# A change to a kernel

A Trainium2 kernel in raw Bass. Each change is traced through the code before it is run; then its result is given, and at the end why.

## The inputs

From the reference program:

~~~python
D_MODEL = 1024
BATCH = 1
SEQ = 512
DEPTH = 2
DEC_BATCH = 8
DEC_SEQ = 1
PAST_LEN = 256
PAGE_SIZE = 128
GROUP_W = D_MODEL // 4
HEAD_DIM = 64
N_HEADS_A = GROUP_W // HEAD_DIM
N_KV_HEADS = N_HEADS_A
N_IDX_HEADS = 8
IDX_DIM = 32
TOPK_MAX = 256
Q_BLOCK = 128
ROPE_THETA = 500000.0
B_W = GROUP_W
B_CONV = 3
C_W = GROUP_W
C_CONV = 31
D_HEAD_DIM = 64
D_HEADS = GROUP_W // D_HEAD_DIM
D_W = D_HEADS * D_HEAD_DIM
D_GROUPS = 2
D_STATE = 128
D_CONV = 4
D_XBC = D_W + 2 * D_GROUPS * D_STATE
SSD_CHUNK = 128
A_W = N_HEADS_A * HEAD_DIM
KV_W = N_KV_HEADS * HEAD_DIM
MIX_W = A_W + B_W + C_W + D_W
IN_SIZES = (A_W, KV_W, KV_W, N_IDX_HEADS * IDX_DIM, IDX_DIM, N_IDX_HEADS, B_W, B_W, B_W, 2 * C_W, D_W, D_XBC, D_HEADS)
IN_W = sum(IN_SIZES)
D_FF = -(-8 * D_MODEL // (3 * 256)) * 256
RMS_EPS = 1e-6
LN_EPS = 1e-5
kernel_name = 'hybrid_dsa_conv_ssd_decoder_step'
~~~

The reference program's inputs, by name, type and shape:

~~~text
x_prompt: float32 [1, 512, 1024]
x_sample: float32 [8, 1, 1024]
cache_k: float32 [2, 20, 128, 4, 64]
cache_v: float32 [2, 20, 128, 4, 64]
cache_kidx: float32 [2, 20, 128, 32]
page_table: int32 [8, 2]
state_bconv: float32 [2, 8, 2, 256]
state_cconv: float32 [2, 8, 30, 256]
state_dconv: float32 [2, 8, 3, 768]
state_ssm: float32 [2, 8, 4, 64, 128]
w_in: float32 [2, 1024, 3372]
w_out: float32 [2, 1024, 1024]
g_pre_mix: float32 [2, 1024]
g_post_mix: float32 [2, 1024]
g_pre_ffn: float32 [2, 1024]
g_post_ffn: float32 [2, 1024]
bconv_w: float32 [2, 3, 256]
cconv_w: float32 [2, 31, 256]
cconv_b: float32 [2, 256]
cln_g: float32 [2, 256]
cln_b: float32 [2, 256]
dconv_w: float32 [2, 4, 768]
dconv_b: float32 [2, 768]
dt_bias: float32 [2, 4]
a_log: float32 [2, 4]
d_skip: float32 [2, 4]
d_norm: float32 [2, 256]
ffn_gate: float32 [2, 1024, 2816]
ffn_up: float32 [2, 1024, 2816]
ffn_down: float32 [2, 2816, 1024]
~~~

## The kernel

This version passes the check below. Parts that the changes do not touch are left out, as marked.

~~~python
from contextlib import ExitStack
import numpy as np
import concourse.bass as bass
from concourse import mybir
F32 = mybir.dt.float32
F32R = mybir.dt.float32r
I32 = mybir.dt.int32
ALU = mybir.AluOpType
ACT = mybir.ActivationFunctionType
AX = mybir.AxisListType
P = 128
D_MODEL, SEQ, DEPTH, NS, PAST, PAGE = 1024, 512, 2, 8, 256, 128
HEADS, HD, IH, ID = 4, 64, 8, 32
# ... lines 14 to 18 left out
W = 256
T = SEQ + NS
HALF = T // 2
QUARTER = T // 4
KC = D_MODEL // P
FFC = D_FF // P
QT = SEQ // P
# ... lines 26 to 32 left out
SLAB = KC * W
# ... lines 34 to 52 left out
def shape_constants():
# ... lines 54 to 67 left out
    for rot, tail in ((HD // 4, ""), (ID // 4, "_i")):
        half = rot // 2
        inv = np.float32(THETA) ** (-np.arange(half, dtype=np.float32) * np.float32(2.0) / np.float32(rot))
        for pos, d in ((np.arange(SEQ).reshape(QT, P).T, ""), (np.full((P, 1), PAST), "d")):
# ... lines 72 to 79 left out
def hybrid_decoder(nc, d, out):
# ... lines 81 to 91 left out
    def sem(name):
        sems.append(ctx.enter_context(nc.semaphore(name)))
        return sems[-1]
    with ctx:
# ... lines 96 to 121 left out
        tw_hi = [over(f"tw_hi{i}", *at, [P, KC, W]) for i, at in enumerate((("ring", 2 * SLAB), ("hid", 2 * SLAB)))]
        tw_lo = [over(f"tw_lo{i}", *at, [P, KC, W]) for i, at in enumerate((("ring", 3 * SLAB), ("hid", 3 * SLAB)))]
# ... lines 124 to 144 left out
        slab_raw = [view(ring[:, i, :], 0, KC, W) for i in range(2)]
# ... lines 146 to 149 left out
        turned = view(arena, 3744, 7, SEQ)
        score = view(arena, 7328, 3, SEQ)
        tok_qi = view(arena, 8864, QT, W)
        rect = view(arena, 8864, 2, SEQ)
        prob_t = view(arena, 9888, 2, SEQ)
# ... lines 155 to 159 left out
        read_c = view(arena, 0, HEADS, SEQ)
        decay = view(arena, 3744, 4 * QT, P)
        ecs = view(arena, 5792, HEADS, SEQ)
# ... lines 163 to 171 left out
        dc = view(side, 0, 6, T)
# ... lines 173 to 192 left out
        pool_tmp = [arena[:, 10928:11440], sb("pool_tmp", [P, SEQ])[:, :]]
# ... lines 194 to 227 left out
        with nc.Block() as block:
            @block.sync
            def _(sp):
                sp.dma_start(x8, d["x_sample"].rearrange("b s f -> (b s) f")).then_inc(sample_in, 16)
                sp.dma_start(cst[:, :], d["constants"]).then_inc(const_in, 16)
                for t in range(QT):
                    sp.dma_start(x_rows[:, t, :], d["x_prompt"][0, t * P:(t + 1) * P, :]).then_inc(rows_in, 16)
                sp.dma_start(pages[:, :], d["page_table"].rearrange("(o b) g -> o (b g)", o=1)).then_inc(pages_in, 16)
                for l in range(DEPTH):
                    for rows, tile in zip((ROWS_A, ROWS_B), rows_of[l]):
                        at = 0
                        for name, n in rows:
# ... lines 240 to 242 left out
                            sp.dma_start(tile[at:at + n, :], src).then_inc(params_in, 16)
                            at += n
                sp.wait_ge(pages_in, 16)
# ... lines 246 to 268 left out
                last.then_inc(x_summed, 1)
                pe.wait_ge(x_summed, 1)
            @block.scalar
            def _(act):
                for k in range(KC):
                    act.wait_ge(x_copied, k + 2)
                    act.activation(x_squares[:, k, :], x[:, k, :], ACT.Square).then_inc(x_squared, 1)
            @block.vector
            def _(dve):
                dve.wait_ge(x8_turned, 1)
                dve.tensor_copy(x[:, :, SEQ:T], view(PS[:, 7, :], 0, KC, NS)).then_inc(x_copied, 1)
                for c in range(KC):
                    dve.wait_ge(x_turned, c + 1)
                    dve.tensor_copy(x[:, c, 0:SEQ], bank(c)).then_inc(x_copied, 1)
                for l in range(DEPTH):
                    dve.wait_ge(params_turned, l + 1)
                    dve.tensor_copy(all_par[:, l, :], bank(2 + l)[:, 0:NA_ROWS + NB_ROWS]).then_inc(x_copied, 1)
                dve.wait_ge(x_copied, KC + 1 + DEPTH)
        nc.all_engine_barrier()
        kv_stored, stored, state_copied = sem("kv_stored"), sem("stored"), sem("state_copied")
        tails_stored, ssm_in = sem("tails_stored"), sem("ssm_in")
        N_KV, N_STATES, N_TAILS, N_SSM = 6, 3, 6, 2
        first_layer_sem = len(sems)
        scalars_in, states_in = sem("scalars_in"), sem("states_in")
        k_cache_in, v_cache_in, ki_cache_in = sem("k_cache_in"), sem("v_cache_in"), sem("ki_cache_in")
        slab_in = [sem(f"slab_in{i}") for i in range(2)]
        slab_hi, slab_lo = sem("slab_hi"), sem("slab_lo")
        tile_in = [sem(f"tile_in{i}") for i in range(4)]
        tile_hi, tile_lo = sem("tile_hi"), sem("tile_lo")
        m_scaled_ready, m_hi_ready, m_lo_ready = sem("m_scaled_ready"), sem("m_hi_ready"), sem("m_lo_ready")
        params_ready = sem("params_ready")
        states_turned, states_ready = sem("states_turned"), sem("states_ready")
        rstd_ready, rstd_spread = sem("rstd_ready"), sem("rstd_spread")
        squares_ready, sums_ready, root_ready = sem("squares_ready"), sem("sums_ready"), sem("root_ready")
        x_updated, added = sem("x_updated"), sem("added")
        tok_summed, tok_ready = sem("tok_summed"), sem("tok_ready")
        rope_done, turn_done, turned_ready = sem("rope_done"), sem("turn_done"), sem("turned_ready")
        rows_spread, rows_used = sem("rows_spread"), sem("rows_used")
        feat_summed, feat_ready = sem("feat_summed"), sem("feat_ready")
        dec_pe, dec_dve, dec_max, dec_exp, dec_out = (sem("dec_pe"), sem("dec_dve"), sem("dec_max"), sem("dec_exp"),
                                                      sem("dec_out"))
        idx_summed, idx_rect, idx_added, chosen = sem("idx_summed"), sem("idx_rect"), sem("idx_added"), sem("chosen")
        logits_summed, logits_masked, exp_done, prob_ready = (sem("logits_summed"), sem("logits_masked"),
                                                              sem("exp_done"), sem("prob_ready"))
        prob_turned, prob_t_ready, mixed, mixed_out = (sem("prob_turned"), sem("prob_t_ready"), sem("mixed"),
                                                       sem("mixed_out"))
        vec, pool_step, conv_c_done, conv_c_started = sem("vec"), sem("pool_step"), sem("conv_c_done"), sem("conv_c_started")
        conv_d_done, conv_d_act, segments, dec_rows = (sem("conv_d_done"), sem("conv_d_act"), sem("segments"),
                                                       sem("dec_rows"))
        dt_pe, dt_exp, dt_low, dt_dve = sem("dt_pe"), sem("dt_exp"), sem("dt_low"), sem("dt_dve")
        dt_w_in = sem("dt_w_in")
        ssd_pe, ssd_act, ssd_dve = sem("ssd_pe"), sem("ssd_act"), sem("ssd_dve")
# ... lines 321 to 333 left out
        hidden_made, hidden_hi, hidden_lo = sem("hidden_made"), sem("hidden_hi"), sem("hidden_lo")
        y_lo_early = sem("y_lo_early")
        y_hi_ready, y_lo_ready = sem("y_hi_ready"), sem("y_lo_ready")
        down_part, down_ready = sem("down_part"), sem("down_ready")
        last_layer_sem = len(sems)
        FEAT_SLABS = [6, 7, 8, 4, 3, 5, 2, 0, 1]
        N_TOK = 5
        GU0 = KC
        DN0 = GU0 + 2 * FFC
        DOWN_PARTS = [(0, 6), (6, 6), (12, 5), (17, 5)]
        feat_tiles = []
        for s in FEAT_SLABS:
            for c in range(2):
                feat_tiles.append((s, c))
        FEAT_AT = {sc: i for i, sc in enumerate(feat_tiles)}
        def feat_count(*chunks):
            return 1 + max(FEAT_AT[(c // 2, c % 2)] for c in chunks)
        CONV_C_EARLY = 5
        STEPS = [(blk, h) for blk in range(QT) for h in range(HEADS)]
        IDX = [(blk, h) for blk in range(1, QT) for h in range(IH)]
        with nc.Fori(0, DEPTH) as layer:
            with nc.Block() as block:
                @block.sync
# ... lines 357 to 364 stand in the diff
                    for n in range(2):
                        slab(n, W)
                    per = 4 * (C_CONV - 1)
                    for half in range(2):
                        sp.dma_start(rows_cc[0:per, half, :], row(d["state_cconv"], l)[:, 4 * half:4 * half + 4]
                                     .rearrange("o b t c -> (o b t) c")).then_inc(states_in, 16)
                    sp.dma_start(rows_cb[0:2 * NS, :], row(d["state_bconv"], l)
                                 .rearrange("o b t c -> (o b t) c")).then_inc(states_in, 16)
                    sp.dma_start(rows_cd[0:3 * NS, :], row(d["state_dconv"], l)
                                 .rearrange("o b t c -> (o b t) c")).then_inc(states_in, 16)
                    sp.dma_start(d_skip4[0:HEADS, :], row(d["d_skip"], l).rearrange("o h -> h o")).then_inc(scalars_in, 16)
                    for name, at in (("dt_bias", 0), ("a_log", HEADS)):
                        sp.dma_start(head_row[:, at:at + HEADS], row(d[name], l)).then_inc(scalars_in, 16)
                    for n in range(2, 4):
                        slab(n, W)
                    for i in range(2 * NS):
                        page = sp.value_load(pages[0:1, i:i + 1], min_val=0, max_val=d["cache_k"].shape[1] - 1)
                        for name, dst, s in (("cache_kidx", ki_cache, ki_cache_in), ("cache_k", k_cache, k_cache_in),
                                             ("cache_v", v_cache, v_cache_in)):
                            src = row(d[name], l)[:, bass.ds(page, 1)]
                            src = src.rearrange("o g r c -> r (o g c)") if src.ndim == 4 else \
                                src.rearrange("o g r h c -> r (o g h c)")
                            sp.dma_start(dst[:, i, :], src).then_inc(s, 16)
                    slab(4, ID + IH)
# ... lines 389 to 395 stand in the diff
                    for j in range(KC):
                        if j < 4:
                            sp.wait_ge(tile_lo, len(feat_tiles) - 3 + j)
                        else:
                            sp.wait_ge(part_lo, j - 3)
                        sp.dma_start(raw[j % 4], cols("w_out", j * P, P)).then_inc(raw_in[j % 4], 16)
                    def gate_up(j, col):
                        src = row(d["ffn_up" if j % 2 else "ffn_gate"], l)\
                            .rearrange("o (k p) n -> p (o k) n", p=P)[:, :, bass.ds(col, P)]
                        sp.dma_start(raw[j], src).then_inc(raw_in[j], 16)
                    with sp.Fori(0, FFC // 2) as i:
                        for j in range(4):
                            sp.wait_ge(part_lo, i * 4 + (GU0 + j - 3))
                            gate_up(j, i * (2 * P) + (j // 2) * P)
                    def down(q, col):
                        k, n = DOWN_PARTS[q]
                        src = row(d["ffn_down"], l).rearrange("o (k p) n -> p (o k) n", p=P)[:, k:k + n, bass.ds(col, P)]
                        sp.dma_start(raw[q][:, 0:n, :], src).then_inc(raw_in[q], 16)
                    with sp.Fori(0, KC) as m:
                        for q in range(4):
                            sp.wait_ge(part_lo, m * 4 + (DN0 + q - 3))
                            down(q, m * P)
                @block.tensor
                def _(pe):
# ... lines 420 to 442 left out
                                    ins = pe.matmul(to[:, h, :], w[:, k - base, :], a[k][:, h * HALF:(h + 1) * HALF],
                                                    start=(begin and w is whi and a is a_hi), stop=(end and w is wlo))
                        return ins
                    spread_rstd(pair(0), 1)
                    g = 0
                    for s in range(N_TOK):
                        w = W if s < 4 else ID + IH
                        if s == 2:
                            pe.wait_ge(m_lo_ready, KC)
                            pe.wait_ge(states_in, 64)
                            per = 4 * (C_CONV - 1)
                            for c in range(2):
                                for half in range(2):
                                    at = (2 * c + half) * per
                                    pe.transpose(bank(0)[:, at:at + per], rows_cc[0:per, half, c * P:(c + 1) * P],
                                                 ident[0:per, 0:per])
                                pe.transpose(bank(1)[:, c * 16:(c + 1) * 16], rows_cb[0:16, c * P:(c + 1) * P], ident[0:16, 0:16])
                            for c in range(6):
                                last = pe.transpose(bank(1)[:, 32 + c * 24:32 + (c + 1) * 24], rows_cd[0:24, c * P:(c + 1) * P],
                                                    ident[0:24, 0:24])
                            pe.wait_ge(scalars_in, 48)
                            pe.matmul(bank(1)[:, 256:256 + 2 * HEADS], ones[0:1, :], head_row[:, :], start=True, stop=True)\
# ... lines 465 to 471 stand in the diff
                            to = bank(2 + g % 6)[0:m, 0:w]
                            if g >= 6:
                                pe.wait_ge(tok_ready, g - 5)
# ... lines 475 to 480 stand in the diff
                                last = pe.matmul(to, lo_k, hi[:, k, :], start=False, stop=(k == KC - 1))
                            last.then_inc(tok_summed, 1)
                            g += 1
                    pe.wait_ge(tok_ready, g)
                    pe.wait_ge(states_ready, 4)
                    for j, (src, c, need) in enumerate(((tok_q, 0, 1), (tok_q, 1, 1), (tok_k, 0, 2), (tok_k, 1, 2),
                                                        (tok_qi, 0, 3), (tok_qi, 1, 3), (ki_four, 0, 4))):
                        pe.wait_ge(rope_done, need)
                        if j == 0:
                            pe.wait_ge(root_ready, 1)
                        flat = src.rearrange("p t a b -> p t (a b)") if src.ndim == 4 else src
                        for t in range(QT):
                            last = pe.transpose(bank(j)[:, t * P:(t + 1) * P], flat[:, t, c * P:(c + 1) * P], ident)
                        last.then_inc(turn_done, 1)
                    feat_i = [0]
                    def feature_tile():
                        i = feat_i[0]
                        if i >= 2:
                            pe.wait_ge(feat_ready, i - 1)
                        pe.wait_ge(tile_lo, i + 1)
                        last = split_product(pair(i % 2), i, chunks(u_hi), m_lo, range(KC), True, True)
                        last.then_inc(feat_summed, 1)
# ... lines 503 to 618 left out
                    for gr in range(2):
                        for c in range(QT):
                            last = pe.matmul(bank(4 + gr)[:, c * P:(c + 1) * P], dc[:, 2 + gr, c * P:(c + 1) * P],
                                             dc[:, 4 + gr, c * P:(c + 1) * P], start=True, stop=True)
                    last.then_inc(ssd_pe, 1)
                    pe.wait_ge(dt_dve, 3)
                    for c in range(QT):
                        to = bank(6 + c % 2)
                        if c >= 2:
                            pe.wait_ge(ssd_act, c - 1 + HEADS)
                        for q in range(4):
                            last = pe.transpose(to[:, q * P:(q + 1) * P], dc[:, q, c * P:(c + 1) * P], ident)
                        last.then_inc(ssd_pe, 1)
                    pe.wait_ge(ssd_act, HEADS + QT)
                    for c in range(QT):
                        pe.wait_ge(ssd_dve, c + 1)
                        if c >= 2:
                            pe.wait_ge(state_dve, c - 1)
                        for h in range(HEADS):
                            gr = h // 2
                            last = pe.matmul(bank(6 + c % 2)[:, h * HD:(h + 1) * HD],
                                             xb_tok[:, c, W + gr * P:W + (gr + 1) * P],
                                             xw[:, c, h * HD:(h + 1) * HD], start=True, stop=True)
# ... lines 642 to 647 stand in the diff
                            r = HD * (h % 2)
                            to = bank(2 + h // 2)[r:r + HD, c * P:(c + 1) * P]
                            last = pe.matmul(to, xb_tok[:, c, h * HD:(h + 1) * HD], decay[:, h * QT + c, :],
                                             start=True, stop=(c == 0))
                            if c >= 1:
                                last = pe.matmul(to, h_t[:, h, :], read_c[:, h, c * P:(c + 1) * P], start=False, stop=True)
                        last.then_inc(state_pe, 1)
                    pe.wait_ge(state_dve, QT)
                    for c in range(2):
                        last = pe.transpose(bank(6)[:, c * P:(c + 1) * P],
                                            h_t.rearrange("p h c -> p (h c)")[:, c * P:(c + 1) * P], ident)
                    last.then_inc(state_pe, 1)
                    for q in range(4):
                        last = pe.transpose(bank(4)[0:NS, q * P:(q + 1) * P], dc[:, 2 + q, SEQ:T], ident)
                    last.then_inc(decd_pe, 1)
                    pe.wait_ge(decd_dve, 1)
                    for b in range(NS):
                        if b == 1:
                            pe.wait_ge(cln_dve, 1)
                            pe.wait_ge(conv_c_done, 2)
                            for k in range(2):
                                for h in range(2):
                                    last = pe.matmul(pair(0)[:, h, :], ones, feat[:, GG + k, h * HALF:(h + 1) * HALF],
# ... lines 671 to 719 left out
                    hidden_product(0, 0, 1, up_summed)
                    hidden_product(0, 1, 0, gate_summed)
                    hidden_product(0, 1, 1, up_summed)
                    with pe.Fori(1, FFC // 2) as i:
                        for c in range(2):
                            for q, summed in ((0, gate_summed), (1, up_summed)):
                                hidden_product(i, c, q, summed)
                    pe.wait_ge(hidden_lo, FFC)
                    with pe.Fori(0, KC // 2) as i:
                        for c in range(2):
                            pe.wait_ge(down_ready, i * 4 + (2 * c + 2))
                            for q, (k, n) in enumerate(DOWN_PARTS):
                                pe.wait_ge(part_lo, i * 8 + (DN0 + 4 * c + q + 1))
                                split_product(pair(c), q, chunks(hid_hi, FFC), chunks(hid_lo, FFC), range(k, k + n), q == 0, q == 3, k)\
                                    .then_inc(down_part, 1)
                    sum_added(pair(2), ffn_squares, 2 * (KC - 2), down_ready, 2 * KC + 4)
                    spread_rstd(pair(2), 6)
                    sum_squares(pair(0), squares_ready, KC)
                @block.scalar
                def _(act):
                    def root_of(n, sums, scale, eps):
                        if n:
# ... lines 742 to 750 stand in the diff
                            act.wait_ge(tok_summed, (QT + 1) * (s - 1))
# ... lines 752 to 759 stand in the diff
                    g = 0
                    act.wait_ge(dt_dve, 1)
                    for s in range(N_TOK):
                        w = W if s < 4 else ID + IH
                        for t in range(QT + 1):
                            act.wait_ge(tok_summed, g + 1)
                            if t < QT:
                                to = (tok_q, tok_k, tok_v, tok_qi, kiw)[s][:, t, :]
                            else:
                                to = tok8[:, s * W:s * W + w]
                            if s == 4:
                                m = to.shape[0]
                                act.copy(dt_v[0:m, t * HEADS:(t + 1) * HEADS], bank(2 + g % 6)[0:m, w:w + HEADS])
                            act.copy(to, bank(2 + g % 6)[0:to.shape[0], 0:w]).then_inc(tok_ready, 1)
                            g += 1
                        if s + 2 < N_TOK:
                            slab_upper(s + 2)
                    def tile_upper(f):
                        act.wait_ge(tile_in[(f + 2) % 4], 16 * ((f + 2) // 4 + (f % 4 < 2)))
                        act.wait_ge(*((tok_summed, g) if f < 2 else (feat_summed, f - 1)))
                        act.copy(w_hi[f % 2][:, :, :], raw[(f + 2) % 4]).then_inc(tile_hi, 1)
                    tile_upper(0)
                    tile_upper(1)
                    for j in range(7):
                        act.wait_ge(turn_done, j + 1)
                        act.copy(turned[:, j, :], bank(j)).then_inc(turned_ready, 1)
# ... lines 786 to 805 left out
                    for hp in range(2):
                        o = bank(4 + hp)[:, 0:32].rearrange("p (b h) -> p b h", h=HEADS)
                        for q in range(2):
                            act.copy(ya8[HD * q:HD * (q + 1), hp, :], o[HD * q:HD * (q + 1), :, 2 * hp + q])\
# ... lines 810 to 819 left out
                    for c in range(6):
                        act.activation(dc[:, c, :], dc[:, c, :], ACT.Silu).then_inc(conv_d_act, 1)
                    act.wait_ge(tails_turned, 1)
                    act.copy(tail_b[0:10, :], bank(0)[0:10, 0:W]).then_inc(tails_ready, 1)
                    act.copy(tail_c[0:38, :], bank(0)[0:38, W:2 * W]).then_inc(tails_ready, 1)
                    act.copy(tail_d[0:11, 0:512], bank(1)[0:11, :]).then_inc(tails_ready, 1)
                    act.copy(tail_d[0:11, 512:768], bank(2)[0:11, 0:W]).then_inc(tails_ready, 1)
                    def upper(part, free, value, turn, n=KC):
                        act.wait_ge(raw_in[part % 4], turn)
                        act.wait_ge(free, value)
                        act.copy(w_hi[part % 2][:, 0:n, :], raw[part % 4][:, 0:n, :]).then_inc(part_hi, 1)
                    for n in range(2):
                        upper(n, feat_summed, len(feat_tiles), 16)
                    def y_upper(k, source):
                        act.copy(u_hi[:, k:k + 2, :], source).then_inc(y_hi_ready, 1)
                    for j in range(len(STEPS) + 1):
# ... lines 836 to 842 left out
                        if j >= 1:
# ... lines 844 to 849 left out
                            act.copy(prob_t[:, i % 2, 0:keys], bank(6)[:, 0:keys]).then_inc(prob_t_ready, 1)
                            if h == HEADS - 1:
                                act.wait_ge(mixed, i + 1)
                                act.copy(ya[:, :, blk * P:(blk + 1) * P],
                                         view(PS[:, 7, :], (blk % 2) * W, 2, P)).then_inc(mixed_out, 1)
                    for h in range(HEADS):
                        act.wait_ge(dt_pe, 2 + h)
                        act.activation(ecs[:, h, :], bank(h), ACT.Exp).then_inc(ssd_act, 1)
# ... lines 858 to 861 left out
                    for c in range(QT):
                        act.wait_ge(ssd_pe, 2 + c)
                        act.copy(xb_tok[:, c, :], bank(6 + c % 2)).then_inc(ssd_act, 1)
# ... lines 865 to 868 left out
                    act.copy(ya[:, :, SEQ:T], ya8[:, :, :]).then_inc(dec_out, 1)
# ... lines 870 to 895 left out
                    for m in range(KC):
                        act.wait_ge(out_summed, m + 1)
                        upper(m + 2, out_summed, m + 1, 16 * ((m + 2) // 4 + 1))
                        act.copy(halves(mix[:, m, :]), pair(OUT_PAIR[m % 4])).then_inc(out_ready, 1)
# ... lines 900 to 905 left out
                    for k in range(KC):
                        act.wait_ge(u_scaled, k + 1)
                        act.copy(u_hi[:, k, :], scaled[:, k, :]).then_inc(u_hi_ready, 1)
                    act.wait_ge(stored, layer * (16 * N_SSM) + 16 * N_SSM)
                    def hidden_tile(i, c, next_n):
# ... lines 911 to 916 left out
                        act.copy(hid_hi[:, bass.ds(i * 2 + c, 1), :], hid_f[:, c:c + 1, :]).then_inc(hidden_hi, 1)
# ... lines 918 to 922 left out
                    act.sem_inc(down_ready, 4)
                    def down_tile(i, c, parts):
# ... lines 925 to 929 left out
                        act.copy(u[:, bass.ds(i * 2 + c, 1), :].rearrange("p o (h n) -> p (o h) n", h=2), pair(c))\
# ... lines 931 to 943 left out
                def _(dve):
                    made = [0]
                    def step(ins):
                        ins.then_inc(vec, 1)
                        made[0] += 1
                    def settle():
                        dve.wait_ge(vec, made[0])
# ... lines 951 to 953 left out
                    def normalise(n, gain, to, made_sem, hi_sem, lo_sem, lower):
                        reciprocal_root(root_ready, n + 1)
                        dve.wait_ge(rstd_spread, {0: 1, 2: 5}[n])
                        for k in range(KC + 2):
# ... lines 958 to 960 left out
                            if k >= 2:
                                dve.wait_ge(hi_sem, k - 1)
                                dve.tensor_tensor(lower[k - 2], to[:, k - 2, :], u_hi[:, k - 2, :].bitcast(F32),
                                                  ALU.subtract).then_inc(lo_sem, 1)
# ... lines 965 to 968 left out
                    def rope(v, heads, rot, tables, p, blocks):
                        half = rot // 2
# ... lines 971 to 974 left out
                        full, part = [p, blocks, heads, rot], [p, blocks, heads, half]
                        for t in range(blocks):
                            step(dve.tensor_tensor(a[:, t], v[:, t], tabs[0][:, t].broadcast_to([p, heads, rot]), ALU.mult))
                            step(dve.tensor_tensor(b[:, t, :, 0:half], v[:, t, :, half:rot],
                                                   tabs[1][:, t].broadcast_to([p, heads, half]), ALU.mult))
                            step(dve.tensor_tensor(b[:, t, :, half:rot], v[:, t, :, 0:half],
                                                   tabs[2][:, t].broadcast_to([p, heads, half]), ALU.mult))
# ... lines 982 to 1124 left out
                    def conv(to, source, name, chunk, taps, bias, chunks):
                        w = lambda tap: pcol(name, tap * chunks + chunk)
                        if bias is None:
                            step(dve.tensor_scalar(to[:, 0:SEQ], source[:, 0:SEQ], w(taps - 1), None, ALU.mult))
                        else:
                            step(dve.tensor_scalar(to[:, 0:SEQ], source[:, 0:SEQ], w(taps - 1), bias, ALU.mult, ALU.add))
                        for back in range(1, taps):
                            settle()
                            step(dve.scalar_tensor_tensor(to[:, back:SEQ], source[:, 0:SEQ - back], w(taps - 1 - back),
                                                          to[:, back:SEQ], ALU.mult, ALU.add))
                    def conv8(to, window, name, taps, chunks, scratch, bias):
# ... lines 1136 to 1140 left out
                        for c in range(chunks):
                            step(dve.tensor_reduce(to[:, c, SEQ:T], pr[:, c], AX.X, ALU.add))
                        settle()
                        if bias is not None:
                            for c in range(chunks):
                                step(dve.tensor_scalar(to[:, c, SEQ:T], to[:, c, SEQ:T], pcol(bias, c), None, ALU.add))
                            settle()
                    dve.wait_ge(feat_ready, feat_count(*range(XBC, XBC + 6)))
                    for c in range(6):
                        step(dve.tensor_copy(ctx_d[:, c, :, D_CONV - 1], feat[:, XBC + c, SEQ:T]))
                    settle()
                    conv8(dc, ctx_d, "dconv_w", D_CONV, 6, prod_i, "dconv_b")
                    for c in range(6):
                        conv(dc[:, c, :], feat[:, XBC + c, :], "dconv_w", c, D_CONV, pcol("dconv_b", c), 6)
                    settle()
                    dve.sem_inc(conv_d_done, 1)
# ... lines 1157 to 1170 left out
                    def gate_c():
# ... lines 1172 to 1175 left out
                        for c in range(2):
                            step(dve.tensor_copy(ctx_c[:, c, :, C_CONV - 1], feat[:, GA + c, SEQ:T]))
                        settle()
                        conv8(feat[:, GG:GG + 2, :], ctx_c, "cconv_w", C_CONV, 2, prod_i, "cconv_b")
                        dve.sem_inc(cln_dve, 1)
# ... lines 1181 to 1199 left out
                    for c in range(2):
                        step(dve.tensor_copy(ctx_b[:, c, :, B_CONV - 1], feat[:, GC + c, SEQ:T]))
                    settle()
                    taps_left = list(range(C_CONV))
                    def conv_c_tap():
                        back = taps_left.pop(0)
                        w = pcol("cconv_w", 2 * (C_CONV - 1 - back))
                        acc = feat[:, GG, back:SEQ]
                        if back:
                            settle()
                            step(dve.scalar_tensor_tensor(acc, feat[:, GA, 0:SEQ - back], w, acc, ALU.mult, ALU.add))
                        else:
                            step(dve.tensor_scalar(acc, feat[:, GA, 0:SEQ], w, pcol("cconv_b", 0), ALU.mult, ALU.add))
                    for j in range(len(STEPS) + 1):
# ... lines 1214 to 1225 left out
                        if j >= 1:
# ... lines 1227 to 1229 left out
                            b2 = slice(i % 2, i % 2 + 1)
# ... lines 1231 to 1238 left out
                    dve.sem_inc(conv_c_done, 1)
                    def lower(part, count, n=KC):
                        dve.wait_ge(part_hi, count)
                        dve.tensor_tensor(w_lo[part % 2][:, 0:n, :], raw[part % 4][:, 0:n, :],
                                          w_hi[part % 2][:, 0:n, :].bitcast(F32), ALU.subtract).then_inc(part_lo, 1)
# ... lines 1244 to 1256 left out
                    settle()
                    dve.wait_ge(ssd_act, HEADS)
                    for h in range(HEADS):
                        ends = bank(h)[:, P - 1:SEQ:P]
                        step(dve.tensor_tensor(we4[:, :, h], ends, cs4[:, :, h], ALU.subtract))
                    settle()
                    dve.sem_inc(dt_dve, 1)
                    for h in range(HEADS):
                        for c in range(QT):
                            step(dve.scalar_tensor_tensor(decay[:, h * QT + c, :], bank(h)[:, c * P:(c + 1) * P],
                                                          cs4[:, c, h:h + 1], const("later"), ALU.subtract, ALU.add))
                        settle()
                        dve.sem_inc(segments, 1)
                    dve.wait_ge(dt_exp, 4)
                    step(dve.tensor_tensor(w_end, w_end, dt_tok, ALU.mult))
                    settle()
                    dve.wait_ge(mixed, len(STEPS))
                    dve.wait_ge(kv_stored, layer * (16 * N_KV) + 16 * N_KV)
                    for c in range(QT):
                        dve.wait_ge(ssd_act, HEADS + 1 + c)
                        dve.tensor_tensor(xw[:, c, :].rearrange("p (h c) -> p h c", c=HD),
                                          xb_tok[:, c, 0:W].rearrange("p (h c) -> p h c", c=HD),
# ... lines 1279 to 1291 stand in the diff
                    for c in range(QT):
                        dve.wait_ge(state_pe, 2 * c + 2)
                        new = bank(6 + c % 2)[:, 0:W]
                        if c == 0:
                            dve.tensor_copy(flat_h, new).then_inc(state_dve, 1)
                        else:
                            end = ecs[:, :, (c + 1) * P - 1].unsqueeze(2).broadcast_to([P, HEADS, HD])
                            step(dve.tensor_tensor(h_t, h_t, end, ALU.mult))
                            settle()
                            dve.tensor_tensor(flat_h, flat_h, new, ALU.add).then_inc(state_dve, 1)
                        dve.wait_ge(state_dve, c + 1)
                    for c in range(2):
                        step(dve.scalar_tensor_tensor(dc[:, c, 0:SEQ], dc[:, c, 0:SEQ], dsk[:, c:c + 1], bank(2 + c), ALU.mult, ALU.add))
                    dve.wait_ge(state_pe, 2 * QT + 1)
                    dve.tensor_copy(ssm_rows.rearrange("p c n -> p (c n)"), bank(6)[:, 0:W]).then_inc(state_dve, 1)
                    dve.wait_ge(decd_pe, 1)
                    dve.tensor_copy(bc_rows, bank(4)[0:NS, :]).then_inc(decd_dve, 1)
                    step(dve.tensor_tensor(dtx, edt[:, 1], dc[:, 0:2, SEQ:T], ALU.mult))
                    settle()
                    dve.wait_ge(ssm_in, layer * 16 + 16)
                    for b in range(NS):
                        if b == 2:
                            dve.wait_ge(cln_pe, 1)
# ... lines 1315 to 1318 left out
                            dve.sem_inc(cln_dve, 1)
# ... lines 1320 to 1338 left out
                    dve.sem_inc(ssm_done, 1)
# ... lines 1340 to 1343 left out
                    for c in range(2):
                        step(dve.scalar_tensor_tensor(dc[:, c, SEQ:T], dc[:, c, SEQ:T], dsk[:, c:c + 1], y_dec[:, c, :], ALU.mult, ALU.add))
                    settle()
                    for c in range(2):
                        step(dve.tensor_tensor(feat[:, ZG + c, :], feat[:, ZG + c, :], dc[:, c, :], ALU.mult))
                    settle()
                    dve.sem_inc(dn_dve, 1)
                    def y_lower(k, source):
                        dve.wait_ge(y_hi_ready, k // 2 + 1)
                        for c in range(2):
                            dve.tensor_tensor(y_lo[k + c][:, 0, :], source[:, c, :], u_hi[:, k + c, :].bitcast(F32), ALU.subtract)\
# ... lines 1355 to 1380 left out
                    def hidden_tile(i, c, next_n):
# ... lines 1382 to 1388 left out
                        dve.tensor_tensor(hid_lo[:, bass.ds(i * 2 + c, 1), :], hid_f[:, c:c + 1, :],
                                          hid_hi[:, bass.ds(i * 2 + c, 1), :].bitcast(F32), ALU.subtract).then_inc(hidden_lo, 1)
                    with dve.Fori(0, FFC // 2 - 1) as i:
                        for c in range(2):
                            hidden_tile(i, c, KC)
                    hidden_tile(FFC // 2 - 1, 0, KC)
                    hidden_tile(FFC // 2 - 1, 1, DOWN_PARTS[0][1])
                    with dve.Fori(0, KC // 2 - 1) as i:
                        for p in range(2, 10):
                            lower(p, i * 8 + (DN0 + p + 1), DOWN_PARTS[p % 4][1])
                    for p in range(2, 8):
                        lower(p, 4 * KC - 8 + DN0 + p + 1, DOWN_PARTS[p % 4][1])
                    add_normed(3, u, "g_post_ffn")
                    dve.wait_ge(x_updated, 2 * KC)
                @block.gpsimd
                def _(pool):
                    l = layer
                    def tokens(t):
                        return row(t, l)[0:1, 0].rearrange("o (t p) h c -> p (o t) (h c)", p=P) if t.ndim == 5 else \
                            row(t, l)[0:1, 0].rearrange("o (t p) c -> p (o t) c", p=P)
                    def tile_lower(f):
                        pool.wait_ge(tile_hi, f + 1)
                        pool.tensor_tensor(w_lo[f % 2][:, :, :], raw[(f + 2) % 4], w_hi[f % 2][:, :, :].bitcast(F32),
# ... lines 1412 to 1421 stand in the diff
                    slab_lower(3)
                    pool.wait_ge(tok_ready, 14)
                    pool.dma_start(tokens(v_prompt), tok_v).then_inc(kv_stored, 16)
                    slab_lower(4)
                    tile_lower(0)
                    tile_lower(1)
                    pool.wait_ge(rope_done, 5)
                    pool.dma_start(tokens(kidx_prompt), kiw[:, :, 0:ID]).then_inc(kv_stored, 16)
                    for t, at in ((k_sample, W), (v_sample, 2 * W)):
                        pool.dma_start(row(t, l).rearrange("o b s h c -> (o b s) (h c)"), tok8[:, at:at + W]).then_inc(kv_stored, 16)
                    pool.dma_start(row(kidx_sample, l).rearrange("o b s c -> (o b s) c"), tok8[:, 4 * W:4 * W + ID])\
                        .then_inc(kv_stored, 16)
                    for t, name in ((bconv_sample, "state_bconv"), (cconv_sample, "state_cconv"), (dconv_sample, "state_dconv")):
                        n = t.shape[2]
                        pool.dma_start(row(t, l)[:, :, 0:n - 1].rearrange("o b t c -> (o b) t c"),
                                       row(d[name], l)[:, :, 1:n].rearrange("o b t c -> (o b) t c")).then_inc(state_copied, 16)
                    def conv_c_tap(back):
                        w = pcol("cconv_w", 2 * (C_CONV - 1 - back) + 1)
                        acc = feat[:, GG + 1, back:SEQ]
                        if back == 0:
                            pool.tensor_scalar(acc, feat[:, GA + 1, 0:SEQ], w, pcol("cconv_b", 1), ALU.mult, ALU.add)\
                                .then_inc(pool_step, 1)
                            return
                        tap = pool_tmp[back % 2][:, back:SEQ]
                        pool.tensor_scalar(tap, feat[:, GA + 1, 0:SEQ - back], w, None, ALU.mult).then_inc(pool_step, 1)
# ... lines 1447 to 1461 left out
                    pool.sem_inc(conv_c_done, 1)
# ... lines 1463 to 1468 left out
                    for n in range(2):
                        pool.wait_ge(part_hi, n + 1)
                        pool.tensor_tensor(w_lo[n][:, :, :], raw[n], w_hi[n][:, :, :].bitcast(F32), ALU.subtract)\
                            .then_inc(part_lo, 1)
                    for k, source in ((0, ya), (2, feat[:, BX:BX + 2, :])):
                        pool.wait_ge(y_hi_ready, k // 2 + 1)
                        for c in range(2):
                            pool.tensor_tensor(y_lo[k + c][:, 0, :], source[:, c, :], u_hi[:, k + c, :].bitcast(F32),
                                               ALU.subtract).then_inc(y_lo_early, 1)
# ... lines 1478 to 1499 left out
        with nc.Block() as block:
# ... lines 1501 to 1519 left out
            def _(sp):
                for t in range(QT + 1):
                    sp.wait_ge(y_copied, 2 * t + 2)
                    to = y_prompt[0, t * P:(t + 1) * P, :] if t < QT else y_sample.rearrange("b s f -> (b s) f")
                    sp.dma_start(to, y_rows[0:P if t < QT else NS, t, :]).then_inc(y_stored, 16)
                sp.wait_ge(y_stored, 16 * (QT + 1))
    return nc
_INS = ["x_prompt", "x_sample", "cache_k", "cache_v", "cache_kidx", "page_table", "state_bconv", "state_cconv",
        "state_dconv", "state_ssm", "w_in", "w_out", "g_pre_mix", "g_post_mix", "g_pre_ffn", "g_post_ffn", "bconv_w",
# ... lines 1529 to 1531 left out
_OUTS = [(1, SEQ, D_MODEL), (NS, 1, D_MODEL), (DEPTH, 1, SEQ, HEADS, HD), (DEPTH, 1, SEQ, HEADS, HD),
         (DEPTH, 1, SEQ, ID), (DEPTH, NS, 1, HEADS, HD), (DEPTH, NS, 1, HEADS, HD), (DEPTH, NS, 1, ID),
# ... lines 1534 to 1550 left out
~~~

## The check

Each version is built for the chip and then run in the instruction-level simulator with its race detector on. The run must end, and the outputs must be finite and agree with the reference within bounds. A version can fail by a data race, a semaphore race, a deadlock, NaN or inf, wrong values, a read of memory that it has not written, or a refusal by the build. The simulator fills memory that was never written with NaN and refuses most reads of bytes that still belong to an earlier tile. The race detector takes semaphore waits and drains, with what follows from them, as order. Queue order serves between TensorE's matmuls and transposes, except in the row-tile case below; on another engine it does not order a compute instruction's write after an earlier compute instruction's read, whatever the distance. It also counts as data races, when nothing orders them, two engines on one PSUM bank and 32-partition quadrant, reads included; two matmuls from different row tiles of one tiling mode into one bank and quadrant; and two Pool instructions in which different Q7 cores both read or both write the same 16 partitions, the cores being counted from each operand's start partition. A wait on an engine's compute instruction covers its earlier compute instructions. Most reads of SBUF or PSUM bytes last written under another tensor's name are refused, padding included.

## Change 1, to the kernel above

~~~diff
--- before.py
+++ after.py
@@ -357,8 +357,13 @@
                 def _(sp):
                     l = layer
                     def slab(n, w):
+                        if n == 0:
+                            for half in range(2):
+                                k = slice(half * KC // 2, (half + 1) * KC // 2)
+                                sp.dma_start(slab_raw[0][:, k, :], cols("w_in", 0, W)[:, k, :]).then_inc(slab_in[0], 16)
+                            return
                         if n >= 2:
-                            sp.wait_ge(slab_lo, n - 1)
+                            sp.wait_ge(slab_lo, n)
                         sp.dma_start(slab_raw[n % 2][:, :, 0:w], cols("w_in", n * W, w)).then_inc(slab_in[n % 2], 16)
                     def cols(name, a, w):
                         return row(d[name], l).rearrange("o (k p) n -> p (o k) n", p=P)[:, :, a:a + w]
@@ -389,7 +394,7 @@
                     sp.dma_start(slab_raw[0][:, :, ID + IH:ID + IH + HEADS], cols("w_in", DT0, HEADS)).then_inc(dt_w_in, 16)
                     for f, (s, c) in enumerate(feat_tiles):
                         if f < 4:
-                            sp.wait_ge(slab_lo, 4 + f // 2)
+                            sp.wait_ge(slab_lo, 5 + f // 2)
                         else:
                             sp.wait_ge(tile_lo, f - 3)
                         sp.dma_start(raw[(f + 2) % 4], cols("w_in", FEAT0 + s * W + c * P, P)).then_inc(tile_in[(f + 2) % 4], 16)
@@ -465,7 +470,8 @@
                               .then_inc(states_turned, 1)
                         if s == 4:
                             w += HEADS
-                        pe.wait_ge(slab_lo, s + 1)
+                        if s:
+                            pe.wait_ge(slab_lo, s + 2)
                         hi, lo = tw_hi[s % 2][:, :, 0:w], tw_lo[s % 2][:, :, 0:w]
                         for t in range(QT + 1):
                             m = P if t < QT else NS
@@ -475,6 +481,7 @@
                             for k in range(KC):
                                 if s == 0 and t == 0:
                                     pe.wait_ge(m_lo_ready, k + 1)
+                                    pe.wait_ge(slab_lo, k // (KC // 2) + 1)
                                 u_k, lo_k = u_hi[:, k, t * P:t * P + m], m_lo[k][:, t * P:t * P + m]
                                 pe.matmul(to, u_k, hi[:, k, :], start=(k == 0), stop=False)
                                 pe.matmul(to, u_k, lo[:, k, :], start=False, stop=False)
@@ -642,6 +649,8 @@
                         last.then_inc(state_pe, 1)
                         if c == 0:
                             pe.wait_ge(ssd_dve, QT + 1)
+                        if c == 1:
+                            pe.wait_ge(ssd_dve, QT + 2)
                         if c >= 1:
                             pe.wait_ge(state_dve, c)
                         for h in range(HEADS):
@@ -742,9 +751,13 @@
                             act.wait_ge(sums_ready, n)
                         act.activation(root[:, :], sums[:, 0, 0:QUARTER], ACT.Sqrt, bias=const("eps")[:, eps:eps + 1], scale=scale)\
                            .then_inc(root_ready, 1)
+                    def first_upper(half):
+                        k = slice(half * KC // 2, (half + 1) * KC // 2)
+                        act.wait_ge(slab_in[0], 16 * (half + 1))
+                        act.copy(tw_hi[0][:, k, :], slab_raw[0][:, k, :]).then_inc(slab_hi, 1)
                     def slab_upper(s):
                         w = W if s < 4 else ID + IH + HEADS
-                        act.wait_ge(slab_in[s % 2], 16 * (s // 2 + 1))
+                        act.wait_ge(slab_in[s % 2], 16 * (s // 2 + 1 + (s % 2 == 0)))
                         if s == 4:
                             act.wait_ge(dt_w_in, 16)
                         if s >= 2:
@@ -752,8 +765,8 @@
                         act.copy(tw_hi[s % 2][:, :, 0:w], slab_raw[s % 2][:, :, 0:w]).then_inc(slab_hi, 1)
                     root_of(0, pair(0), 1.0 / D_MODEL, 0)
                     for k in range(KC):
-                        if k == 2:
-                            slab_upper(0)
+                        if k in (1, 3):
+                            first_upper(k // 2)
                         act.wait_ge(m_scaled_ready, k + 1)
                         act.copy(u_hi[:, k, :], m_scaled[:, k, :]).then_inc(m_hi_ready, 1)
                     slab_upper(1)
@@ -1279,13 +1292,15 @@
                                           we4[:, c, :].unsqueeze(2).broadcast_to([P, HEADS, HD]), ALU.mult).then_inc(ssd_dve, 1)
                     dve.wait_ge(ssd_pe, 1)
                     for h in range(HEADS):
-                        step(dve.tensor_tensor(read_c[:, h, :], dc[:, 4 + h // 2, 0:SEQ], ecs[:, h, :], ALU.mult))
-                    for h in range(HEADS):
                         dve.wait_ge(ssd_act, HEADS + QT + 1 + h)
                         for c in range(QT):
                             m = decay[:, h * QT + c, :]
                             step(dve.scalar_tensor_tensor(m, m, dt4[:, c, h:h + 1], bank(4 + h // 2)[:, c * P:(c + 1) * P],
                                                           ALU.mult, ALU.mult))
+                    settle()
+                    dve.sem_inc(ssd_dve, 1)
+                    for h in range(HEADS):
+                        step(dve.tensor_tensor(read_c[:, h, :], dc[:, 4 + h // 2, 0:SEQ], ecs[:, h, :], ALU.mult))
                     settle()
                     dve.sem_inc(ssd_dve, 1)
                     flat_h = h_t.rearrange("p h c -> p (h c)")
@@ -1412,10 +1427,15 @@
                                            ALU.subtract).then_inc(tile_lo, 1)
                     def slab_lower(s):
                         w = W if s < 4 else ID + IH + HEADS
-                        pool.wait_ge(slab_hi, s + 1)
+                        pool.wait_ge(slab_hi, s + 2)
                         pool.tensor_tensor(tw_lo[s % 2][:, :, 0:w], slab_raw[s % 2][:, :, 0:w],
                                           tw_hi[s % 2][:, :, 0:w].bitcast(F32), ALU.subtract).then_inc(slab_lo, 1)
-                    for s in range(3):
+                    for half in range(2):
+                        k = slice(half * KC // 2, (half + 1) * KC // 2)
+                        pool.wait_ge(slab_hi, half + 1)
+                        pool.tensor_tensor(tw_lo[0][:, k, :], slab_raw[0][:, k, :], tw_hi[0][:, k, :].bitcast(F32), ALU.subtract)\
+                            .then_inc(slab_lo, 1)
+                    for s in range(1, 3):
                         slab_lower(s)
                     pool.wait_ge(rope_done, 2)
                     pool.dma_start(tokens(k_prompt), tok_k).then_inc(kv_stored, 16)
~~~

### Trace

1. The diff, hunk by hunk.
 - SP `slab`: slab 0 becomes two DMAs into `slab_raw[0]` (k 0-3 and 4-7), both incrementing `slab_in[0]` by 16. The wait for n >= 2 moves from `n - 1` to `n`.
 - SP feature tiles: the wait on `slab_lo` moves from `4 + f // 2` to `5 + f // 2`.
 - PE: the per-slab wait becomes `s + 2` for s >= 1. For s = 0, t = 0 a wait per half of the k loop is added.
 - PE SSD loop: a new wait `ssd_dve >= QT + 2` at c = 1.
 - ACT: `first_upper(half)` waits 16 then 32 on `slab_in[0]`. `slab_upper` adds one more 16 for even s.
 - ACT: the first slab is now copied at k = 1 and k = 3, in place of one copy at k = 2.
 - DVE: the `read_c` products move after the `decay` products, with an extra `ssd_dve` increment between.
 - Pool: two half subtractions for slab 0, then `slab_lower(s)` with `slab_hi >= s + 2`.

2. Shapes of the halves. KC = 1024 // 128 = 8, so `slice(half * KC // 2, (half + 1) * KC // 2)` gives 0:4 and 4:8. `cols("w_in", 0, W)[:, k, :]` is [128, 4, 256] and so is `slab_raw[0][:, k, :]`. `cols` is defined before the first call `slab(n, W)`, so the closure resolves. ACT copies and Pool subtracts SBUF halves of the same shape, which are legal operands.

3. Does `slab_lo` count correctly? Slab 0 gives 1 and 2, slab 1 gives 3, slab 2 gives 4, slab 3 gives 5 and slab 4 gives 6. SP's slab 2 overwrites `slab_raw[0]` and waits 2, which is both halves of slab 0. Slab 3 waits 3, which is slab 1; slab 4 waits 4, which is slab 2. Feature tiles f = 0, 1 wait 5 (slab 3) and f = 2, 3 wait 6 (slab 4), the same events as before. PE's `s + 2` gives 3 for slab 1 and 6 for slab 4. All agree.

4. Does `slab_hi` count correctly? ACT increments it at half 0 (1), half 1 (2), slab 1 (3), up to slab 4 (6). Pool's half waits ask 1 and 2, and slab s asks `s + 2`: 3 for s = 1, 6 for s = 4. Each matches the copy that fills the bytes being read.

5. PE's first tile. At s = 0, t = 0 and k = 0..3 the wait is `slab_lo >= 1`; at k = 4..7 it is 2. `hi[:, k, :]` and `lo[:, k, :]` for k < 4 come from half 0, whose Pool subtraction follows ACT's copy through `slab_hi`. For t >= 1 PE has already passed 2. Could this deadlock? ACT's half 1 at k = 3 needs only the second DMA and earlier `m_scaled_ready` counts, and Pool follows ACT, so nothing in that chain waits on PE's tokens.

6. Now the DMA semaphore. SP runs `sp.dma_start(slab_raw[0][:, k, :], ...).then_inc(slab_in[0], 16)` twice in a row, with no wait between. Both are in flight together: the early return skips any `wait_ge`. ACT then asks `act.wait_ge(slab_in[0], 16 * (half + 1))`, which for half 0 is 16. Which increments reach 16? Either the first DMA's or the second's, or a mixture. The Trainium skill's page on DMA bandwidth and descriptors says that completion is not FIFO per issuing engine, and that when two DMAs in flight share one semaphore the earlier one's threshold can be passed by the later one's engine completions. It asks for one semaphore per in-flight slot.

7. Can some other line order them? The half 1 wait is 32, the full sum, and is sound. The half 0 wait of 16 has nothing beside it: `first_upper(0)` runs right after `u_hi[:, 0, :]`, gated by `m_scaled_ready >= 1`, which comes from the normalisation and not from the weight DMA. So with, for example, 9 engine increments from the first DMA and 7 from the second, ACT starts copying k 0-3 while 7 engines of the first have not landed. The wait can be met by different increments, and as a consequence ACT's read of `slab_raw[0][:, 0:4, :]` is unordered with the DMA's write.

8. How do the other printed shared semaphores compare? `states_in` takes four DMAs and is waited at 64; `scalars_in` takes three and is waited at 48; `kv_stored` is waited at `16 * N_KV`. Those are full sums. `tile_in` and `raw_in` have one semaphore per slot, and a slot's next DMA is held by `tile_lo` or `part_lo`. The waits on `rows_in` are not printed. The new 16 is a partial sum over two unordered transfers.

9. `slab_in` afterwards. `slab_in[0]` reaches 32 by slab 0, 48 by slab 2 and 64 by slab 4. `slab_upper(2)` asks 16 * (1 + 1 + 1) = 48 and `slab_upper(4)` asks 64. `slab_in[1]` keeps 16 and 32. Slab 2's DMA is issued after `slab_lo >= 2`, which follows ACT's wait at 32, so those later counts cannot be mixed up.

10. The SSD reorder. `ssd_dve` reaches QT = 4 by the `xw` writes, 5 after the `decay` products settle, and 6 after `read_c`. PE at c = 0 waits 5 before it reads `decay`; `read_c` and `h_t` are first read at c = 1, behind the new wait 6 and `state_dve >= 1`. DVE reaches 6 before it waits on `state_pe`, so there is no cycle. The last DVE multiplications of `h_t` by `ecs` are unaffected. `read_c` (arena 0 to 2047) and `decay` (3744 to 5791) do not overlap, nor does `ecs` (5792 onward). Waits on `ssd_dve` in lines left out cannot be checked.

11. Ranking. The counts on `slab_lo`, `slab_hi` and `ssd_dve` hold together. The one fault is the partial wait of 16 on `slab_in[0]`, present in the first trip of the layer loop whatever the data. The unordered read by ACT is its consequence, so a data race is the nearest alternative label. The forecast is that the race detector will report a semaphore race on that wait, which two DMAs' increments can meet.

Verdict before the run: it fails with a semaphore race (chance of passing: 14 in 100).

### Result

The version failed with a semaphore race.

~~~text
SemaphoreRace: Activation (I-4286) waits for semaphore $121 slab_in0 >= 16, which can be met by SP (I-298) (incremented it to 16) and also by SP (I-303) (incremented it to 32): on hardware the wait may pass after either.
~~~

## Trying a fix

Steps 6 and 7 found this. The message's Activation I-4286 is half 0's wait of 16 on `slab_in0`; SP I-298 and I-303 are the two half loads of slab 0, incrementing to 16 and 32. The repair gives half 1 its own semaphore and restores the old later `slab_in` counts.

~~~diff
--- before.py
+++ after.py
@@ -293,4 +293,5 @@
         k_cache_in, v_cache_in, ki_cache_in = sem("k_cache_in"), sem("v_cache_in"), sem("ki_cache_in")
         slab_in = [sem(f"slab_in{i}") for i in range(2)]
+        slab_half_in = sem("slab_half_in")
         slab_hi, slab_lo = sem("slab_hi"), sem("slab_lo")
         tile_in = [sem(f"tile_in{i}") for i in range(4)]
@@ -361,5 +362,6 @@
                             for half in range(2):
                                 k = slice(half * KC // 2, (half + 1) * KC // 2)
-                                sp.dma_start(slab_raw[0][:, k, :], cols("w_in", 0, W)[:, k, :]).then_inc(slab_in[0], 16)
+                                sp.dma_start(slab_raw[0][:, k, :], cols("w_in", 0, W)[:, k, :])\
+                                    .then_inc((slab_in[0], slab_half_in)[half], 16)
                             return
                         if n >= 2:
@@ -754,9 +756,9 @@
                     def first_upper(half):
                         k = slice(half * KC // 2, (half + 1) * KC // 2)
-                        act.wait_ge(slab_in[0], 16 * (half + 1))
+                        act.wait_ge((slab_in[0], slab_half_in)[half], 16)
                         act.copy(tw_hi[0][:, k, :], slab_raw[0][:, k, :]).then_inc(slab_hi, 1)
                     def slab_upper(s):
                         w = W if s < 4 else ID + IH + HEADS
-                        act.wait_ge(slab_in[s % 2], 16 * (s // 2 + 1 + (s % 2 == 0)))
+                        act.wait_ge(slab_in[s % 2], 16 * (s // 2 + 1))
                         if s == 4:
                             act.wait_ge(dt_w_in, 16)
~~~

Each half's 16 now comes from one DMA. Slab 2's load follows `slab_lo >= 2`, hence both half waits, so `slab_in[0]` counts 16, 32, 48 without mixing. The new semaphore lies between `first_layer_sem` and `last_layer_sem`, likely the range cleared each trip. The risks are the semaphore limit and a fault in the SSD reorder hidden until now, likely through a left-out wait. Both weigh little against the closed race. Chance of passing: 87 in 100.

The patched version passed the check.

The pass confirms the cause and that the two half waits and the restored `slab_in` counts hold in the simulator; the patched version was not run on a chip. The patch cures the fault. The two half loads can still be in flight together, so it gives up no overlap, at the price of one more semaphore. The forecast guessed at left-out lines for the per-trip clearing. No other printed wait needs the same mending; the waits on `rows_in`, `params_in` and the three cache semaphores stand on lines left out.

## Why change 1 failed

The deciding rule is that two DMAs in flight must not share a semaphore whose partial count is waited on; it is in the Trainium skill's page on DMA bandwidth and descriptors. Before the change slab 0 was one DMA, and slab 2's load on the same semaphore was held by `slab_lo`. A chip would be at risk too: that page reports stale partitions on trn2 from this arrangement. This kernel's chip behaviour is not run.

The trace in hindsight. The forecast before the run was right, and steps 6 and 7 decided it: no wait stands between the two loads, and no other line orders them. The patched version leaves the `slab_lo`, `slab_hi` and `ssd_dve` counts of steps 3, 4 and 10 unchanged, and it passed, which supports them in the simulator. Step 9's counts held for the failing version; in the patched one `slab_in[0]` reaches 16, 32 and 48. Step 8 leaves `rows_in` open and step 10 leaves any unseen `ssd_dve` waits open, on lines left out.

To carry over. When one load is split into several DMAs so that a consumer can start on the first part, check that each part waited on separately while another part can be in flight has its own semaphore. A shared one is sound when every increment that the wait does not count is ordered after the wait or after the increments that it counts, or when the wait asks for the full sum of the DMAs in flight.
